# A change to a kernel

A Trainium2 kernel in raw Bass. Each change is traced through the code before it is run; then its result is given, and at the end why.

## The inputs

From the reference program:

~~~python
D_MODEL = 1024
BATCH = 1
SEQ = 256
DEPTH = 1
CHUNK = 64
Q_BLOCK = 128
MEM_LEN = 256
EPS = 1e-6
MLA_HEADS = 4
MLA_Q_RANK = 256
MLA_KV_RANK = 128
MLA_NOPE = 64
MLA_ROPE = 32
MLA_V = 128
ROPE_THETA = 10000.0
FOX_HEADS = 4
FOX_DIM = 64
CHK_HEADS = 4
CHK_DIM = 64
CHK_LEFT = 8
BAND = (CHK_LEFT + 1) * CHUNK
REL_MAX = 128
REL_SIZE = (CHUNK - 1) + REL_MAX + 1
A_WIDTH = MLA_HEADS * MLA_V
B_WIDTH = FOX_HEADS * FOX_DIM
C_WIDTH = CHK_HEADS * CHK_DIM
MIX_WIDTH = A_WIDTH + B_WIDTH + C_WIDTH
IN_SIZES = (MLA_Q_RANK, MLA_KV_RANK, MLA_ROPE,
            B_WIDTH, B_WIDTH, B_WIDTH, FOX_HEADS,
            C_WIDTH, C_WIDTH, C_WIDTH)
IN_WIDTH = sum(IN_SIZES)
IN_SPLIT_POINTS = tuple(int(v) for v in np.cumsum(IN_SIZES)[:-1])
CROSS_HEADS = 4
CROSS_DIM = 128
CROSS_WIDTH = CROSS_HEADS * CROSS_DIM
FFN_HIDDEN = ((-(-(8 * D_MODEL) // 3) + 255) // 256) * 256
DEPTH_2 = 2
N_EVEN = (DEPTH_2 + 1) // 2
N_ODD = DEPTH_2 // 2
GM_GROUPS = 4
GM_CH = D_MODEL // 8
def setup_inputs(seed=0):
    out = dict(first_inputs(seed))
    for name, value in second_inputs(seed + 1).items():
        if name != "x":
            out[name + "_2"] = value
    return out
def setup_inputs(seed=0):
    import zlib
    import numpy as np
    out = dict(_drawn_inputs(seed))
    spreads = {}
    factors = {'norm_cross': 8.0,
     'norm_mem': 6.01,
     'norm_mix_2': 5.898,
     'norm_ffn_2': 38.6,
     'ev_g_v_2': 41.723,
     'ev_b_s_2': 30.842,
     'ev_pool_scale_2': 22.169,
     'od_lam_q1_2': 64.0,
     'od_lam_k1_2': 64.0,
     'od_lam_q2_2': 131.375,
     'od_lam_k2_2': 7.397,
     'od_g_sub_2': 200.0,
     'final_norm_2': 22.5,
     'norm_ffn': 5.046}
    for name, (base, spread) in spreads.items():
        noise = np.random.default_rng([zlib.crc32(name.encode()), seed]).standard_normal(out[name].shape)
        drawn = base * np.exp(spread * noise) if base else spread * noise
        out[name] = jnp.asarray(drawn.astype(out[name].dtype))
    for name, factor in factors.items():
        out[name] = (out[name] * factor).astype(out[name].dtype)
    return out
~~~

## The kernel

This version passes the check below. Parts that the changes do not touch are left out, as marked.

~~~python
from contextlib import ExitStack
import numpy as np
import concourse.bass as bass
from concourse import mybir
P = 128
D = 1024
KT = D // P
T = 256
NB = T // P
EPS = 1e-6
NEG = -1e30
MLA_H, NOPE, ROPE, MLA_V = 4, 64, 32, 128
# ... lines 13 to 18 left out
SUB = 2.0 ** -40
SUB_MAX = 2.0 ** 26
SUM_MAX = 3.4028234663852886e38 * SUB * SUB
# ... lines 22 to 59 left out
def program(nc, d, out, probes=None, upto=99):
    ctx = ExitStack()
    with ctx:
        def sb(name, n, dt=F32):
            return ctx.enter_context(nc.sbuf_tensor(name, [P, n], dt))
        sems = {}
        def sem(name):
            if name not in sems:
                sems[name] = ctx.enter_context(nc.semaphore(name))
            return sems[name]
# ... lines 70 to 81 left out
        def col(name, i=0, n=None):
# ... lines 83 to 92 left out
        def r3(a, n):
            return a.rearrange("p (a b) -> p a b", a=n)
# ... lines 95 to 127 left out
        ffn = Region(start_reuse)
# ... lines 129 to 139 left out
        diag_2 = two.take(D)
# ... lines 141 to 151 left out
        rt3 = r3(three.take(4 * 512), 4)
# ... lines 153 to 160 left out
        diag_3 = three.take(D)
# ... lines 162 to 194 left out
        newton = sb("newton", 32)
        shared = (("HN", NB * D), ("HT", KT * T), ("ring", SLOTS * SLOT))
        with ExitStack() as whole_floats:
            hn_flat, ht_flat, ring = [whole_floats.enter_context(nc.sbuf_tensor(name, [P, n], F32))[:, :] for name, n in shared]
        hn_r, ht_r, ring_r = [sb(f"{name}_rounded", n, F32R)[:, :] for name, n in shared]
        HN = hn_flat.rearrange("p (b n) -> p b n", b=NB)
        HT = ht_flat.rearrange("p (k t) -> p k t", k=KT)
        def norm(src, dst, segs, junk=None):
            return dict(src=src, dst=dst, segs=segs, junk=junk or dst)
        whole = [(0, D)]
        NORMS = {
# ... lines 206 to 225 left out
        ss, rms, rstd = stat[:, 0:76], stat[:, 76:152], stat[:, 152:228]
        def widths(segs):
            groups = []
            for i, (lo, hi) in enumerate(segs):
                if groups and groups[-1][2] == hi - lo:
                    groups[-1][1] += 1
                else:
                    groups.append([i, i + 1, hi - lo])
            return groups
# ... lines 235 to 287 left out
        chunk_no = {name: i for i, name in enumerate(STREAM)}
# ... lines 289 to 301 left out
        def drained(ins, name):
            ins.then_inc(sem(f"drained{tile_no[name] % 8}"), 1)
# ... lines 304 to 311 left out
        act_e = r3(hn_flat[:, 0:512], 2)
        act_l = r3(hn_r[:, 0:512], 2)
        act_h = r3(hn_r[:, 512:1024], 2)
        g2_row = hn_flat[:, 1024:2048]
        hot = hn_flat.rearrange("p (u a t n) -> p u a t n", u=2, a=2, t=GROUP)
# ... lines 317 to 319 left out
        def _(pe):
# ... lines 321 to 326 left out
            def publish(ins, name):
                ins.then_inc(sem(f"filled{tile_no[name] % 8}"), 1)
                return sem(f"filled{tile_no[name] % 8}"), tile_no[name] // 8 + 1
            def rows(chunk, name, src, w, n, nk=KT):
                for b in range(NB):
                    t = claim((name, b))
                    for k in range(nk):
                        mm = pe.matmul(t[:, 0:n], src[:, k, b * P:(b + 1) * P], w[:, k, :],
                                       start=(k == 0), stop=(k == nk - 1))
                    released[chunk] = publish(mm, (name, b))
            def turned(chunk, name, src, w, n):
                for i in range(n // 256):
                    t = claim((name, i))
                    for j in range(2):
                        for k in range(KT):
                            mm = pe.matmul(t[:, j * T:(j + 1) * T], w[:, k, i * 256 + j * P:i * 256 + (j + 1) * P],
                                           src[:, k, :], start=(k == 0), stop=(k == KT - 1))
# ... lines 344 to 351 stand in the diff
                            mm = pe.transpose(t[:, (k - i) * P:(k - i + 1) * P], n["dst"](b)[:, k * P:(k + 1) * P], ident)
                        publish(mm, (norm, b, i))
            def turn_heads(name, src, width, heads):
                for b in range(NB):
                    for i in range(0, heads, 4):
                        t = claim((name, b, i))
                        for h in range(i, i + 4):
                            mm = pe.transpose(t[0:width, (h - i) * P:(h - i + 1) * P],
                                              src[:, b, h * width:(h + 1) * width], ident)
                        publish(mm, (name, b, i))
            def scores(u):
                for half in range(2):
                    t = claim(("s", u["no"], half))
                    for m in range(2):
                        pairs = u["qk"][2 * half + m]
                        for i, (q, k) in enumerate(pairs):
                            mm = pe.matmul(t[:, m * T:(m + 1) * T], q, k, start=(i == 0), stop=(i == len(pairs) - 1))
                    publish(mm, ("s", u["no"], half))
            def turn_probs(u):
                pe.wait_ge(sem("probs"), u["no"] + 1)
                for half in range(2):
                    t = claim(("pt", u["no"], half))
# ... lines 374 to 377 left out
                    publish(mm, ("pt", u["no"], half))
            def values(u):
                pe.wait_ge(sem("probs_turned"), u["no"] + 1)
                t = claim(("o", u["no"]))
# ... lines 382 to 385 left out
                publish(mm, ("o", u["no"]))
            def attention(units):
                scores(units[0])
                scores(units[1])
                for i, u in enumerate(units):
# ... lines 391 to 450 left out
            for i in range(2):
                wait_weights(pe, ("wo", i))
# ... lines 453 to 456 left out
            pe.wait_ge(sem("h_ready"), H_READY["cross"])
# ... lines 458 to 465 left out
            wait_weights(pe, ("wco",))
# ... lines 467 to 476 left out
            pe.wait_ge(sem("h_ready"), H_READY["ffn"])
# ... lines 478 to 483 left out
            down = [claim(("down", b, half)) for b in range(NB) for half in range(2)]
# ... lines 485 to 505 left out
            def experts(l):
                turn(f"peer_{l}")
                pe.wait_ge(sem("h_ready"), H_READY[f"peer_{l}"])
# ... lines 509 to 568 left out
                pe.sem_inc(sem("expert_used"), 1)
# ... lines 570 to 582 left out
            pe.wait_ge(sem("h_ready"), H_READY["mix_0"])
# ... lines 584 to 591 left out
            spread("b_s", diag_2, 4)
# ... lines 593 to 617 left out
            spread("g1_0", hn_flat)
            for i in range(2):
                wait_weights(pe, ("evo", i))
                rows(("evo", i), ("evo", i), HT, r3(weights(("evo", i)), KT), 512)
            experts(0)
            turn("mix_1")
            pe.wait_ge(sem("h_ready"), H_READY["mix_1"])
# ... lines 625 to 635 left out
            spread("g1_1", diag_3)
            for i in range(2):
                wait_weights(pe, ("odo", i))
                rows(("odo", i), ("odo", i), HT, r3(weights(("odo", i)), KT), 512)
            experts(1)
            spread("end2", diag_3)
        @block.scalar
        def _(act):
            own = [0]
            def step(ins):
                own[0] += 1
# ... lines 647 to 668 stand in the diff
                drained(ins, name)
            def stored(name):
                last = name_of_last[0]
                i = tile_no[last]
                act.wait_ge(sem(f"drained{i % 8}"), i // 8 + 1)
                act.sem_inc(sem("stored"), 1)
            name_of_last = [None]
            def put(dst, name, func=ACT.Copy, src=None):
                store(dst, name, func, src)
                name_of_last[0] = name
            def soft(u):
                k = u["no"] % 3
                act.wait_ge(sem("maxima"), u["no"] + 1)
                for m in range(4):
                    ins = act.activation(u["p"][:, m, :], u["s"][:, m, :], ACT.Exp, bias=mx[:, k, m:m + 1], accum_out=sums[:, k, m:m + 1])
                ins.then_inc(sem("probs"), 1)
            def put_probs(u):
                for half in range(2):
                    put(u["pt"][:, 2 * half:2 * half + 2].rearrange("p m a q -> p (m a q)"), ("pt", u["no"], half))
                i = tile_no[("pt", u["no"], 1)]
                act.wait_ge(sem(f"drained{i % 8}"), i // 8 + 1)
                act.sem_inc(sem("probs_turned"), 1)
            def attention(units):
                soft(units[0])
                for i, u in enumerate(units):
# ... lines 694 to 698 left out
            root("mix")
            act.wait_ge(sem("mem_loaded"), 16)
            root("mem")
            act.wait_ge(sem("consts"), 48)
            act.activation(cact[:, :], col("c"), ACT.Silu).then_inc(sem("cact"), 1)
            for b in range(NB):
                put(pa[:, b, :], (("win", 0), b), src=lambda t: t[:, 0:416])
            i = tile_no[(("win", 0), 1)]
            act.wait_ge(sem(f"drained{i % 8}"), i // 8 + 1)
            root("lat")
            for i in range(2):
                put(fqk[:, 2 * i:2 * i + 2].rearrange("p a t -> p (a t)"), (("win", 1), i))
            for b in range(NB):
                put(pc[:, b, :], (("win", 2), b), src=lambda t: t[:, 0:260])
# ... lines 713 to 715 left out
            for b in range(NB):
                put(pe_[:, b, :], (("win", 4), b), src=lambda t: t[:, 0:256])
            stored("win")
            for b in range(NB):
                put(mq[:, b, :], ("mq", b), src=lambda t: t[:, 0:384])
            for half in range(2):
                for b in range(NB):
                    put(mkv[:, b, half * 384:(half + 1) * 384], ("mkv", half, b), src=lambda t: t[:, 0:384])
# ... lines 724 to 730 left out
            for name, dst in (("mq_t", mq_t), ("mk_t", mk_t)):
                for b in range(NB):
                    put(dst[0:QK, :, b * P:(b + 1) * P], (name, b, 0), src=lambda t: r3(t[0:QK, :], 4))
                    i = tile_no[(name, b, 0)]
                    act.wait_ge(sem(f"drained{i % 8}"), i // 8 + 1)
                    act.sem_inc(sem("heads_turned"), 1)
            for b in range(NB):
                put(cross_v[:, b, :], ("cv", b))
            stored("cv")
# ... lines 740 to 747 stand in the diff
            attention(ATT["cross"])
            for b in range(NB):
                put(cross_t[:, :, b * P:(b + 1) * P], ("cross_t", b, 0), src=lambda t: r3(t, 4))
# ... lines 751 to 758 stand in the diff
                put(silu_g[:, i % 2], (("gu", i), 0), ACT.Silu)
# ... lines 760 to 774 stand in the diff
                        put(pq_t[:, s:s + 2].rearrange("p a t -> p (a t)"), (("pq", l, i), j))
                    stored(f"pq_{l}_{i}")
                    for b in range(NB):
                        put(sc[:, 4 * i:4 * i + 4, b, :], (f"sc_{l}", b, i), src=lambda t: r3(t, 4))
                    stored(f"sc_{l}_{i}")
# ... lines 780 to 791 left out
                i = tile_no[("spread", f"g2_{l}", 4)]
                act.wait_ge(sem(f"drained{i % 8}"), i // 8 + 1)
                act.sem_inc(sem("g2_row"), 1)
                with act.Fori(0, TILES // 2) as i:
# ... lines 796 to 803 stand in the diff
                put(vg[:, b, :], (("ev", 1), b), ACT.Gelu)
            stored("vg")
            for b in range(NB):
                put(pl[:, b, :], (("ev", 2), b))
            put(bs_row.rearrange("p a b -> p (a b)"), ("spread", "b_s", 0))
            stored("ev")
            for g in range(0, 4, 2):
# ... lines 811 to 813 left out
                act.sem_inc(sem("pooled"), 1)
            act.wait_ge(sem("v_var"), 1)
            act.activation(bn.rearrange("p (b n) -> p b n", b=2)[:, :, 2:3], bn.rearrange("p (b n) -> p b n", b=2)[:, :, 1:2],
                           ACT.Sqrt, bias=eps).then_inc(sem("v_root"), 1)
            for i in range(0, 8, 4):
# ... lines 819 to 826 stand in the diff
                if i in (1, 3):
                    stored(f"od{i}")
            stored("od")
            act.wait_ge(sem("angles"), 1)
# ... lines 831 to 834 left out
            for a, (name, dst) in enumerate((("dq_t", dq_t), ("dk_t", dk_t))):
                for b in range(NB):
                    for h in (0, 4):
                        put(dst[:, h:h + 4, b * P:(b + 1) * P], (name, b, h), src=lambda t: r3(t, 4))
                        i = tile_no[(name, b, h)]
                        act.wait_ge(sem(f"drained{i % 8}"), i // 8 + 1)
                        act.sem_inc(sem("heads_turned"), 1)
            attention(ATT["diff"])
            act.wait_ge(sem("y_ready"), 2)
            root("sub")
            for i in range(0, 8, 4):
# ... lines 846 to 853 stand in the diff
            def step(ins):
                own[0] += 1
                ins.then_inc(sem("dve_steps"), 1)
            def settle(but=0):
                if own[0] > but:
# ... lines 859 to 876 stand in the diff
                step(dve.tensor_tensor(sq, sq, mean, ALU.mult))
                settle()
                step(dve.tensor_scalar(sq, sq, -0.5, 1.5, ALU.mult, ALU.add))
                settle()
# ... lines 881 to 917 stand in the diff
                        drained(dve.tensor_tensor(part, part, t, ALU.add), name)
                    else:
                        tmp = hn_flat[:, (2 * b + half) * 512:(2 * b + half + 1) * 512]
# ... lines 921 to 929 stand in the diff
                    t = wait_tile(dve, ("s", u["no"], half))
                    dst = u["s"][:, 2 * half:2 * half + 2, :]
                    if u["mask"] is None:
                        ins = dve.tensor_scalar(dst, r3(t, 2), u["scale"], None, ALU.mult)
                    else:
# ... lines 935 to 938 left out
                        ins = dve.scalar_tensor_tensor(out=dst, in0=r3(t, 2), scalar=u["scale"], in1=mask, op0=ALU.mult, op1=ALU.add)
                    drained(ins, ("s", u["no"], half))
                wait_own_tile(("s", u["no"], 1))
                dve.tensor_reduce(mx[:, k, :], u["s"], AX, ALU.max, negate=True).then_inc(sem("maxima"), 1)
            def weigh(u):
                k = u["no"] % 2
                dve.wait_ge(sem("probs"), u["no"] + 1)
                step(dve.reciprocal(rinv[:, k, :], sums[:, u["no"] % 3, :]))
# ... lines 947 to 952 left out
                t = wait_tile(dve, ("o", u["no"]))
                n = 4 * u["dv"]
                if u["kind"] in ("fox", "chk"):
                    dst = u["out"].rearrange("p (a b n) -> p b a n", a=2, b=2)
                    src = t[:, 0:n].rearrange("p (b a n) -> p b a n", a=2, b=2)
                    w = w.rearrange("p (b a) -> p b a", b=2).unsqueeze(3).to_broadcast([P, 2, 2, u["dv"]])
                else:
                    dst = r3(u["out"] if u["kind"] != "diff" else dtmp[:, k, :], 4)
                    src, w = r3(t[:, 0:n], 4), bc(w, u["dv"])
                drained(dve.tensor_tensor(dst, src, w, ALU.mult), ("o", u["no"]))
                if u["kind"] == "diff":
                    wait_own_tile(("o", u["no"]))
                    pair = dtmp[:, k, :].rearrange("p (m h n) -> p h m n", h=2, m=2)
                    step(dve.tensor_tensor(r3(u["out"], 2), pair[:, :, 0, :], pair[:, :, 1, :], ALU.add))
            def attention(units):
                soft(units[0])
                soft(units[1])
                for i, u in enumerate(units):
                    if i + 2 < len(units):
                        dve.wait_ge(sem("probs"), u["no"] + 1)
                        soft(units[i + 2])
                    weigh(u)
                wait_own_tile(("o", units[-1]["no"]))
# ... lines 976 to 978 left out
            def modulation_sum():
# ... lines 980 to 987 left out
                for k in range(KT):
                    for h in range(2):
                        part, wk = acc[:, h * 256:(h + 1) * 256], w[:, k, h * 256:(h + 1) * 256]
                        if k == 0:
                            ins = dve.tensor_scalar(part, wk, cact[:, 0:1], None, ALU.mult)
                        else:
                            settle(1)
                            ins = dve.scalar_tensor_tensor(out=part, in0=wk, scalar=cact[:, k:k + 1], in1=part, op0=ALU.mult, op1=ALU.add)
                        step(ins)
                settle()
                dve.sem_inc(sem("ada_summed"), 1)
                released[name] = (sem("ada_summed"), i + 1)
            def modulation_put():
# ... lines 1001 to 1004 left out
                drained(dve.tensor_tensor(MOD[:, at_:at_ + 4], t[:, 0:4], col("ada_b", at_, 4), ALU.add), name)
# ... lines 1006 to 1017 left out
            def rotate(dst1, dst2, x1, x2, c, s, tmp):
                settle()
                for i, (x, y) in enumerate(((x1, c), (x2, s), (x1, s), (x2, c))):
                    step(dve.tensor_tensor(tmp[i], x, y, ALU.mult))
                settle()
                step(dve.tensor_tensor(dst1, tmp[0], tmp[1], ALU.subtract))
                step(dve.tensor_tensor(dst2, tmp[2], tmp[3], ALU.add))
# ... lines 1025 to 1028 left out
            scale("mix")
            gain("mix", HT, col("norm_mix"))
            dve.wait_ge(sem("masks"), 64)
            for h in range(4):
                step(dve.tensor_tensor(relb[:, :, h, :], relb[:, :, h, :], chunked, ALU.add))
            scale("mem")
            scale("lat")
            lat_g = cols[:, COLS["q_norm"][0]:COLS["q_norm"][0] + 3]
            gain("lat", lat_t, lat_g, nk=3)
            gain("mem", mem_t, col("norm_mem"))
            dve.wait_ge(sem("stored"), STORED["pc"])
            step(dve.tensor_tensor(fz[:, 0], pc[:, :, 256:260], col("f_bias").unsqueeze(1).to_broadcast([P, NB, 4]), ALU.add))
# ... lines 1041 to 1045 left out
            dve.sem_inc(sem("forget_in"), 1)
            dve.wait_ge(sem("stored"), STORED["mla"])
            for b in range(NB):
# ... lines 1049 to 1051 left out
                tmp = [r3(rtmp[:, i, :], 4) for i in range(4)]
                rotate(q[:, :, 64:80], q[:, :, 80:96], q[:, :, 64:80], q[:, :, 80:96], c, s, tmp)
# ... lines 1054 to 1056 left out
                tmp = [rtmp[:, i, 0:16] for i in range(4)]
                rotate(k[:, 0, 64:80], k[:, 0, 80:96], pa[:, b, 384:400], pa[:, b, 400:416], rot[:, b, 0:16], rot[:, b, 16:32], tmp)
# ... lines 1059 to 1062 left out
            dve.sem_inc(sem("roped"), 1)
# ... lines 1064 to 1066 left out
            for b in range(NB):
                step(dve.tensor_scalar(flb[:, b], bc(fz[:, 1, b, :], T), 8.0, None, ALU.mult))
                step(dve.tensor_scalar(nfl[:, b], bc(fz[:, 1, b, :], P), -8.0, None, ALU.mult))
            settle()
            dve.sem_inc(sem("forget"), 1)
            modulation_sum()
            attention(ATT["self"])
# ... lines 1074 to 1082 stand in the diff
            modulation_put()
            attention(ATT["cross"])
# ... lines 1085 to 1092 stand in the diff
                t = wait_tile(dve, (("gu", i), 1))
                ins = dve.tensor_tensor(act_t[:, 2 * i:2 * i + 2, :], r3(silu_g[:, i % 2], 2), r3(t, 2), ALU.mult)
                drained(ins, (("gu", i), 1))
                wait_own_tile((("gu", i), 1))
                dve.sem_inc(sem("act_ready"), 1)
                modulation_sum()
                modulation_put()
            for c in range(6):
# ... lines 1101 to 1113 stand in the diff
                        ins = dve.tensor_tensor(dst[:, b, half * 512:(half + 1) * 512], HN[:, b, half * 512:(half + 1) * 512], t, ALU.mult)
                        if b == NB - 1:
                            drained(ins, ("spread", name, 4 * half))
                        else:
# ... lines 1118 to 1127 stand in the diff
                def best_16(chains):
                    others = len(chains) - 1
                    for op in range(5):
                        for src, rest, v, at_ in chains:
                            settle(others)
                            if op == 0:
                                ins = dve.max(v[:, lo], src)
                            elif op == 1:
                                ins = dve.max_index(at_[:, lo], v[:, lo], src)
                            elif op == 2:
                                ins = dve.match_replace(rest, v[:, lo], src, 4 * NEG)
                            elif op == 3:
                                ins = dve.max(v[:, hi], rest)
                            else:
                                ins = dve.max_index(at_[:, hi], v[:, hi], rest)
                            step(ins)
                    settle()
                for i in range(4):
                    m = slice(4 * i, 4 * i + 4)
# ... lines 1147 to 1150 left out
                    step(dve.tensor_tensor(cand[:, m, 0:16], v0[:, :, 0:1].to_broadcast([P, 4, TOPK]), v1, ALU.add))
                    step(dve.tensor_tensor(cand[:, m, 16:72].rearrange("p m (i j) -> p m i j", j=8),
                                           v0[:, :, 1:8].unsqueeze(3).to_broadcast([P, 4, 7, 8]),
                                           v1[:, :, 0:8].unsqueeze(2).to_broadcast([P, 4, 7, 8]), ALU.add))
                    step(dve.tensor_tensor(cand[:, m, 72:80], v0[:, :, 8:16], v1[:, :, 0:1].to_broadcast([P, 4, 8]), ALU.add))
# ... lines 1156 to 1159 left out
                    q = slice(64 * i, 64 * i + 64)
                    p_ = fin_p[:, q]
                    row, column, whole_p = fin_f[:, 0, q], fin_f[:, 1, q], fin_f[:, 2, q]
# ... lines 1163 to 1166 left out
                    step(dve.tensor_tensor(fin_v[:, m], fin_v[:, m], bc(gsum[:, 0, m], TOPK), ALU.subtract))
# ... lines 1168 to 1170 left out
                    dve.sem_inc(sem("gate_in"), 1)
                    step(dve.tensor_scalar(row, row, -1.0, 0.0, ALU.add, ALU.max))
                    step(dve.scalar_tensor_tensor(out=column, in0=whole_p, scalar=72.0, in1=column, op0=ALU.is_lt, op1=ALU.mult))
                    settle(1)
                    step(dve.scalar_tensor_tensor(out=row, in0=whole_p, scalar=-64.0, in1=row, op0=ALU.add, op1=ALU.max))
# ... lines 1176 to 1180 left out
                    for a in range(2):
                        step(dve.tensor_tensor(r3(eq[:, a], 64), iota[:, 0:TOPK].unsqueeze(1).to_broadcast([P, 64, TOPK]),
                                               bc(fin_f[:, a, q], TOPK), ALU.is_equal))
# ... lines 1184 to 1200 left out
                dve.sem_inc(sem("chosen"), 1)
                for b in range(NB):
# ... lines 1203 to 1205 left out
                    dve.sem_inc(sem("slots"), 1)
                def one_hots(u, at_):
                    for t in range(GROUP):
                        dve.tensor_scalar(hot[:, u, 0, t, :], iota, slots_t[:, 0, bass.ds(at_ + t, 1)], None, ALU.is_equal)
                        ins = dve.tensor_scalar(hot[:, u, 1, t, :], iota, slots_t[:, 1, bass.ds(at_ + t, 1)],
                                                slots_t[:, 2, bass.ds(at_ + t, 1)], ALU.is_equal, ALU.mult)
                    ins.then_inc(sem("hot"), 1)
# ... lines 1213 to 1219 left out
                diagonal(f"g2_{l}", hn_flat, mod(l, 5))
                def high(dst, src):
                    return dve.tensor_copy(dst, src)
                def low(dst, src, h):
                    return dve.tensor_tensor(dst, src, h.bitcast(F32), ALU.subtract)
                def arrived(kind, n, turn=None):
                    s = n % E_SLOTS
                    count = 16 * (l * len(range(s, TILES, E_SLOTS)) + n // E_SLOTS + 1)
                    dve.wait_ge(sem(f"expert_{kind}{s}_arrived"), count if turn is None else turn * (16 * STEP // E_SLOTS) + count)
# ... lines 1229 to 1241 left out
                def expert(j, turn=None, more_u=True, more_v=True):
                    def at_(n, each=1):
                        return n if turn is None else turn * (STEP * each) + n
# ... lines 1245 to 1247 left out
                    g = gates[:, :, bass.ds(n, 1)].rearrange("p t o -> p (t o)") if turn is not None else gates[:, :, j]
# ... lines 1249 to 1269 left out
                    for j in range(STEP):
                        expert(j, i)
                expert(TILES - 2, more_u=False)
                split_base -= 1
                expert(TILES - 1, more_u=False, more_v=False)
# ... lines 1275 to 1288 stand in the diff
            for i in range(3):
                modulation_sum()
                modulation_put()
            modulation_put()
            diagonal("b_s", diag_2, col("b_s"), 4)
# ... lines 1294 to 1305 left out
            dve.sem_inc(sem("v_var"), 1)
            dve.wait_ge(sem("v_root"), 1)
            step(dve.reciprocal(bnv[:, :, 3:4], bnv[:, :, 2:3]))
# ... lines 1309 to 1312 left out
            dve.sem_inc(sem("spatial_in"), 1)
            for g in range(0, 4, 2):
                t = wait_tile(dve, ("mixed", g))
                drained(dve.tensor_tensor(HT[:, 4 + g:6 + g, :], r3(t, 2), bc(col("pool_scale", g, 2), T), ALU.mult), ("mixed", g))
            dve.wait_ge(sem("stored"), STORED["ev"])
            for b in range(NB):
                part = HT[:, 0:4, b * P:(b + 1) * P]
                t = wait_tile(dve, ("spatial", b))
                drained(dve.tensor_tensor(part, r3(t, 4), bc(col("g_v"), P), ALU.mult), ("spatial", b))
                wait_own_tile(("spatial", b))
                step(dve.tensor_tensor(part, part, bs_row, ALU.add))
                settle()
                step(dve.tensor_tensor(part, part, ug_t[:, :, b * P:(b + 1) * P], ALU.mult))
            settle()
# ... lines 1327 to 1333 stand in the diff
            settle()
            for b in range(NB):
                step(dve.tensor_scalar(ang[:, 0, b, :], inv_f, posf[:, b:b + 1], None, ALU.mult))
            settle()
# ... lines 1338 to 1341 left out
            step(dve.tensor_scalar(ang[:, 1], ang[:, 0], float(1 / two_pi), magic, ALU.mult, ALU.add))
# ... lines 1343 to 1345 left out
            for p in (p1, p2, p3):
                step(dve.scalar_tensor_tensor(out=ang[:, 0], in0=ang[:, 1], scalar=-float(p), in1=ang[:, 0], op0=ALU.mult, op1=ALU.add))
# ... lines 1348 to 1350 left out
            step(dve.tensor_scalar(ang[:, 3], ang[:, 0], float(np.pi / 2), None, ALU.add))
# ... lines 1352 to 1354 left out
            step(dve.tensor_tensor(ang[:, 3], ang[:, 3], ang[:, 1], ALU.add))
# ... lines 1356 to 1358 left out
            dve.sem_inc(sem("angles"), 1)
# ... lines 1360 to 1362 left out
            step(dve.tensor_reduce(lam2, lam_p, AX, ALU.add))
            settle()
            dve.sem_inc(sem("lam_in"), 1)
            step(dve.memset(coef, 1.0))
            step(dve.memset(vec[:, 58:59], EPS * SUB * SUB))
            step(dve.tensor_scalar(vec[:, 56:57], col("g_sub"), 1.0 - LAM_INIT, None, ALU.mult))
            scale("mix_1")
            g = mod_gain(col("norm_mix_2", 8, 8), 1, 1)
            gain("mix_1", HT, g, mod(1, 0))
# ... lines 1372 to 1377 left out
            for a in range(2):
                dve.wait_ge(sem("stored"), STORED[f"od{2 * a + 1}"])
                for b in range(NB):
# ... lines 1381 to 1384 left out
                    rotate(y[:, :, 0:32], y[:, :, 32:64], x[:, :, 0:32], x[:, :, 32:64], c, s, [r3(rt3[:, i, :], 16) for i in range(4)])
                settle()
                dve.sem_inc(sem("roped"), 1)
# ... lines 1388 to 1390 left out
            step(dve.tensor_scalar(do, do, -SUB_MAX, None, ALU.max))
            settle()
            dve.sem_inc(sem("y_ready"), 1)
            scale("sub")
# ... lines 1395 to 1401 stand in the diff
            end_rows("end2", HN)
        @block.sync
        def _(sp):
            sp.dma_start(X.rearrange("p b n -> p (b n)"), d["x"]).then_inc(sem("x_loaded"), 16)
            sp.dma_start(cols[:, :], d["cols"]).then_inc(sem("consts"), 16)
            sp.dma_start(ident, d["perm"][:, 0:P]).then_inc(sem("consts"), 16)
            sp.dma_start(iota, d["perm"][:, P:2 * P]).then_inc(sem("consts"), 16)
            def load(i):
                name = STREAM[i]
                if i >= SLOTS:
                    s, v = released[STREAM[i - SLOTS]]
                    sp.wait_ge(s, v)
                sp.dma_start(weights(name), d["stream"][i, :, 0:SIZE.get(name, SLOT)]).then_inc(sem(f"arrived{i % SLOTS}"), 16)
            def load_experts(l):
                for j in range(SLOTS):
                    i = chunk_no[("pq", l, 3)] - j
                    s, v = released[STREAM[i]]
                    sp.wait_ge(s, v)
                base = l * TILES
                def fetch(s, src_u, src_v, scored=None, used=None):
                    if scored is not None:
                        sp.wait_ge(sem("expert_scored"), scored)
                    sp.dma_start(exp_u[:, s, :], src_u).then_inc(sem(f"expert_u{s}_arrived"), 16)
                    if used is not None:
                        sp.wait_ge(sem("expert_used"), used)
                    sp.dma_start(exp_v[:, s, :], src_v).then_inc(sem(f"expert_v{s}_arrived"), 16)
# ... lines 1428 to 1431 left out
                with sp.Fori(0, turns) as i:
# ... lines 1433 to 1438 left out
                sp.wait_ge(sem("expert_used"), (l + 1) * (TILES + 1))
            def load_keys(l):
                sp.dma_start(keys_t.rearrange("p s n -> p (s n)"), d["keys"][l]).then_inc(sem("keys_loaded"), 16)
            load(0)
            sp.dma_start(mem.rearrange("p b n -> p (b n)"), d["mem"]).then_inc(sem("mem_loaded"), 16)
            load(1)
            sp.dma_start(arena[:, 0:3 * 2 * T], d["masks"]).then_inc(sem("masks"), 16)
            sp.dma_start(rot.rearrange("p b n -> p (b n)"), d["rot"]).then_inc(sem("masks"), 16)
            sp.dma_start(relb.rearrange("p b h k -> p (b h k)"), d["rel"]).then_inc(sem("masks"), 16)
            sp.dma_start(pos_i[:, :], d["pos"]).then_inc(sem("masks"), 16)
            for i in range(2, len(STREAM)):
# ... lines 1450 to 1456 stand in the diff
                    sp.dma_start(probes[k_], src_.rearrange("p b n -> p (b n)")).then_inc(sem("dbg"), 16)
                    sp.wait_ge(sem("dbg"), 16 * [1, 2, 3, 5, 4][k_])
                if name == ("evs",):
                    sp.wait_ge(sem("x_ready"), X_READY["end1"])
                    sp.dma_start(pool_mat.rearrange("p s g t -> p (s g t)"), d["pool"]).then_inc(sem("pool_mat"), 16)
                    sp.dma_start(tri_2, d["masks"][:, 4 * T:4 * T + P]).then_inc(sem("pool_mat"), 16)
                if name == ("evs",):
                    load_keys(0)
                if name == ("od", SLOTS):
                    sp.wait_ge(sem("x_ready"), X_READY["peer_0"])
# ... lines 1467 to 1470 left out
                if name == ("pq", 0, 3):
                    sp.dma_start(causal_3.rearrange("p b k -> p (b k)"), d["masks"][:, 0:2 * T]).then_inc(sem("consts3"), 16)
                    sp.dma_start(inv_f, d["inv_f"]).then_inc(sem("consts3"), 16)
                    sp.dma_start(lam_in.rearrange("p a n -> p (a n)"), d["lam"]).then_inc(sem("consts3"), 16)
            sp.wait_ge(sem("x_ready"), X_READY["end2"])
            for b in range(NB):
# ... lines 1477 to 1483 stand in the diff
def _tiles(w):
    k, n = w.shape
    return w.reshape(k // P, P, n).transpose(1, 0, 2).reshape(P, -1)
def _layout(a):
# ... lines 1488 to 1490 left out
    w_in, ckv, gu, down = m["w_in"][0], m["w_ckv"][0], m["w_gu"][0], m["w_down"][0]
    ev, od = m["ev_w_in_2"][0], m["od_w_in_2"][0]
    for i, name in enumerate(STREAM):
        kind, j = name[0], name[1] if len(name) > 1 else 0
        c = slice(512 * j, 512 * j + 512)
# ... lines 1496 to 1503 left out
        elif kind == "wo":
# ... lines 1505 to 1507 left out
        elif kind == "wco":
# ... lines 1509 to 1511 left out
        elif kind == "down":
            t = _tiles(down[512 * j:min(512 * j + 512, FFN)])
# ... lines 1514 to 1519 left out
        elif kind == "evo":
# ... lines 1521 to 1549 left out
    for g, w in enumerate(WINDOWS):
        for t in range(T):
            lo = max(0, t + 1 - w)
# ... lines 1553 to 1580 left out
~~~

## The check

Each version is built for the chip and then run in the instruction-level simulator with its race detector on. The run must end, and the outputs must be finite and agree with the reference within bounds. A version can fail by a data race, a semaphore race, a deadlock, NaN or inf, wrong values, a read of memory that it has not written, or a refusal by the build. The simulator fills memory that was never written with NaN and refuses most reads of bytes that still belong to an earlier tile.

## Change 1, to the kernel above

~~~diff
--- before.py
+++ after.py
@@ -344,8 +344,8 @@
                     released[chunk] = publish(mm, (name, i))
             def turn(norm, nk=KT, src=None, waits=True):
                 n = NORMS[norm]
-                pe.wait_ge(sem("normed"), n["no"] + 1)
                 for b in range(NB):
+                    pe.wait_ge(sem("normed"), NB * n["no"] + b + 1)
                     for i in range(0, nk, 4):
                         t = claim((norm, b, i))
                         for k in range(i, min(i + 4, nk)):
@@ -647,22 +647,23 @@
                 ins.then_inc(sem("act_steps"), 1)
             def settle():
                 act.wait_ge(sem("act_steps"), own[0])
-            def root(name):
+            def root(name, x=None):
                 n = NORMS[name]
+                ns = len(n["segs"])
                 for b in range(NB):
+                    if x is not None:
+                        act.wait_ge(sem("x_ready"), X_READY[x] - NB + b + 1)
+                    c = n["col"] + b * ns
                     for i, (lo, hi) in enumerate(n["segs"]):
-                        c = n["col"] + b * len(n["segs"]) + i
-                        step(act.activation(n["junk"](b)[:, lo:hi], n["src"](b)[:, lo:hi], ACT.Square, accum_out=ss[:, c:c + 1]))
-                settle()
-                ns = len(n["segs"])
-                groups = widths(n["segs"])
-                for b in range(NB):
-                    for g, (i, j, width) in enumerate(groups):
-                        c = n["col"] + b * ns
+                        step(act.activation(n["junk"](b)[:, lo:hi], n["src"](b)[:, lo:hi], ACT.Square, accum_out=ss[:, c + i:c + i + 1]))
+                    settle()
+                    for i, j, width in widths(n["segs"]):
                         ins = act.activation(rms[:, c + i:c + j], ss[:, c + i:c + j], ACT.Sqrt, bias=vec[:, 58:59] if name == "sub" else eps,
                                              scale=1.0 / width)
-                        if b == NB - 1 and g == len(groups) - 1:
+                        if j == ns:
                             ins.then_inc(sem("rooted"), 1)
+                        else:
+                            step(ins)
             def store(dst, name, func=ACT.Copy, src=None):
                 t = wait_tile(act, name)
                 ins = act.activation(dst, t if src is None else src(t), func)
@@ -740,8 +741,7 @@
             attention(ATT["self"])
             act.wait_ge(sem("y_ready"), 1)
             root("y")
-            act.wait_ge(sem("x_ready"), X_READY["wo"])
-            root("cross")
+            root("cross", "wo")
             for i in range(2):
                 put(cross_q[:, 2 * i:2 * i + 2].rearrange("p a t -> p (a t)"), ("wcq", i))
             stored("wcq")
@@ -751,8 +751,7 @@
                 i = tile_no[("cross_t", b, 0)]
                 act.wait_ge(sem(f"drained{i % 8}"), i // 8 + 1)
                 act.sem_inc(sem("heads_turned"), 1)
-            act.wait_ge(sem("x_ready"), X_READY["wco"])
-            root("ffn")
+            root("ffn", "wco")
             for i in range(FT // 2):
                 if i >= 2:
                     act.wait_ge(sem("act_ready"), i - 1)
@@ -760,15 +759,13 @@
                 t = tile_no[(("gu", i), 0)]
                 act.wait_ge(sem(f"drained{t % 8}"), t // 8 + 1)
                 act.sem_inc(sem("silu"), 1)
-            act.wait_ge(sem("x_ready"), X_READY["down"])
-            root("end1")
+            root("end1", "down")
             def experts(l):
                 def gate_exp(i):
                     act.wait_ge(sem("gate_in"), 4 * l + i + 1)
                     act.activation(chosen_h[:, 2, 2 * i:2 * i + 2], fin_v[:, 4 * i:4 * i + 4].rearrange("p (h b) k -> p h b k", b=NB), ACT.Exp)\
                        .then_inc(sem("gate_exp"), 1)
-                act.wait_ge(sem("x_ready"), X_READY[f"mix_{l}"])
-                root(f"peer_{l}")
+                root(f"peer_{l}", f"mix_{l}")
                 for i in range(4):
                     for j in range(2):
                         s = 4 * i + 2 * j
@@ -796,8 +793,7 @@
                     for a in range(2):
                         act.wait_ge(sem("expert_scored"), i * 2 + (l * TILES + a + 1))
                         act.activation(act_e[:, a, :], ps[:, 4 + a, 0:T], ACT.Gelu).then_inc(sem("expert_act"), 1)
-            act.wait_ge(sem("x_ready"), X_READY["end1"])
-            root("mix_0")
+            root("mix_0", "end1")
             for i in range(2):
                 put(ug_t[:, 2 * i:2 * i + 2].rearrange("p a t -> p (a t)"), (("ev", 0), i), ACT.Gelu)
             for b in range(NB):
@@ -819,8 +815,7 @@
                 put(diag_2[:, i * P:(i + 4) * P], ("spread", "g1_0", i))
             stored("g1_0")
             experts(0)
-            act.wait_ge(sem("x_ready"), X_READY["peer_0"])
-            root("mix_1")
+            root("mix_1", "peer_0")
             for i in range(6):
                 for b in range(NB):
                     put(proj[:, b, i * 512:(i + 1) * 512], (("od", i), b))
@@ -846,8 +841,7 @@
                 put(rt3.rearrange("p a n -> p (a n)")[:, i * P:(i + 4) * P], ("spread", "g1_1", i))
             stored("g1_1")
             experts(1)
-            act.wait_ge(sem("x_ready"), X_READY["peer_1"])
-            root("end2")
+            root("end2", "peer_1")
         @block.vector
         def _(dve):
             own = [0]
@@ -859,18 +853,17 @@
                     dve.wait_ge(sem("dve_steps"), own[0] - but)
             def bc(a, n):
                 return a.unsqueeze(2).to_broadcast([a.shape[0], a.shape[1], n])
-            def scale(name):
+            def scale_block(name, b):
                 n = NORMS[name]
-                dve.wait_ge(sem("rooted"), n["no"] + 1)
-                a, b_ = n["col"], n["col"] + 2 * len(n["segs"])
-                r = rstd[:, a:b_]
-                step(dve.reciprocal(r, rms[:, a:b_]))
-                mean, sq = newton[:, 0:b_ - a], newton[:, 16:16 + b_ - a]
+                ns = len(n["segs"])
+                dve.wait_ge(sem("rooted"), NB * n["no"] + b + 1)
+                c = slice(n["col"] + b * ns, n["col"] + (b + 1) * ns)
+                r = rstd[:, c]
+                step(dve.reciprocal(r, rms[:, c]))
+                mean, sq = newton[:, 16 * b:16 * b + ns], newton[:, 16 * b + 8:16 * b + 8 + ns]
                 e = EPS * SUB * SUB if name == "sub" else EPS
-                ns = len(n["segs"])
-                for b in range(NB):
-                    for i, j, width in widths(n["segs"]):
-                        step(dve.tensor_scalar(mean[:, b * ns + i:b * ns + j], ss[:, a + b * ns + i:a + b * ns + j], 1.0 / width, e, ALU.mult, ALU.add))
+                for i, j, width in widths(n["segs"]):
+                    step(dve.tensor_scalar(mean[:, i:j], ss[:, c][:, i:j], 1.0 / width, e, ALU.mult, ALU.add))
                 settle()
                 step(dve.tensor_tensor(sq, r, r, ALU.mult))
                 settle()
@@ -881,37 +874,41 @@
                 step(dve.tensor_tensor(r, r, sq, ALU.mult))
                 settle()
                 if name == "sub":
-                    step(dve.scalar_tensor_tensor(out=rstd[:, a:b_], in0=ss[:, a:b_], scalar=SUM_MAX, in1=rstd[:, a:b_], op0=ALU.is_le, op1=ALU.mult))
+                    step(dve.scalar_tensor_tensor(out=r, in0=ss[:, c], scalar=SUM_MAX, in1=r, op0=ALU.is_le, op1=ALU.mult))
                     settle()
-                for b in range(NB):
-                    for i, (lo, hi) in enumerate(n["segs"]):
-                        c = n["col"] + b * len(n["segs"]) + i
-                        ins = dve.tensor_scalar(n["dst"](b)[:, lo:hi], n["src"](b)[:, lo:hi], rstd[:, c:c + 1], None, ALU.mult)
-                        if b == NB - 1 and i == len(n["segs"]) - 1:
-                            ins.then_inc(sem("normed"), 1)
-                        else:
-                            step(ins)
+                for i, (lo, hi) in enumerate(n["segs"]):
+                    ins = dve.tensor_scalar(n["dst"](b)[:, lo:hi], n["src"](b)[:, lo:hi], r[:, i:i + 1], None, ALU.mult)
+                    if i == ns - 1:
+                        ins.then_inc(sem("normed"), 1)
+                    else:
+                        step(ins)
+            def scale(name, blocks=range(NB)):
+                for b in blocks:
+                    scale_block(name, b)
             def gain(name, dst, g, shift=None, nk=KT):
                 ins = None
                 for b in range(NB):
                     for i in range(0, nk, 4):
                         j = min(i + 4, nk)
                         t = wait_tile(dve, (name, b, i))
-                        part = dst[:, i:j, b * P:(b + 1) * P]
-                        ins = dve.tensor_tensor(part, r3(t[:, 0:(j - i) * P], j - i), bc(g[:, i:j], P), ALU.mult)
+                        if shift is None:
+                            part = dst[:, i:j, b * P:(b + 1) * P]
+                            ins = dve.tensor_tensor(part, r3(t[:, 0:(j - i) * P], j - i), bc(g[:, i:j], P), ALU.mult)
+                        else:
+                            for k in range(i, j):
+                                ins = dve.tensor_scalar(dst[:, k, b * P:(b + 1) * P], t[:, (k - i) * P:(k - i + 1) * P], g[:, k:k + 1],
+                                                        shift[:, k:k + 1], ALU.mult, ALU.add)
+                                if k < j - 1:
+                                    step(ins)
                         drained(ins, (name, b, i))
                 wait_own_tile((name, b, i))
-                if shift is not None:
-                    for b in range(NB):
-                        part = dst[:, :, b * P:(b + 1) * P]
-                        step(dve.tensor_tensor(part, part, bc(shift, P), ALU.add))
-                    settle()
+                settle()
                 dve.sem_inc(sem("h_ready"), 1)
             def wait_own_tile(name):
                 i = tile_no[name]
                 dve.wait_ge(sem(f"drained{i % 8}"), i // 8 + 1)
-            def add_to_x(tiles, row=None):
-                for (b, half), name in tiles:
+            def add_to_x(tiles, row=None, norm=None):
+                for n, ((b, half), name) in enumerate(tiles):
                     t = wait_tile(dve, name)
                     part = X[:, b, half * 512:(half + 1) * 512]
                     if row is None:
@@ -921,9 +918,13 @@
                         drained(dve.tensor_tensor(tmp, t, row[:, half * 512:(half + 1) * 512], ALU.mult), name)
                         wait_own_tile(name)
                         step(dve.tensor_tensor(part, part, tmp, ALU.add))
-                wait_own_tile(name)
-                settle()
-                dve.sem_inc(sem("x_ready"), 1)
+                    if half == 1:
+                        for tile_ in range(n + 1):
+                            wait_own_tile(tiles[tile_][1])
+                        settle()
+                        dve.sem_inc(sem("x_ready"), 1)
+                        if b == 0:
+                            scale_block(norm, 0)
             def soft(u):
                 k = u["no"] % 3
                 for half in range(2):
@@ -1074,9 +1075,9 @@
             dve.sem_inc(sem("y_ready"), 1)
             scale("y")
             gain("y", HT, col("out_norm"))
-            add_to_x([((b, i), (("wo", i), b)) for i in range(2) for b in range(NB)])
+            add_to_x([((b, i), (("wo", i), b)) for i in range(2) for b in range(NB)], norm="cross")
             modulation_put()
-            scale("cross")
+            scale("cross", [1])
             modulation_sum()
             gain("cross", HT, col("norm_cross"))
             modulation_sum()
@@ -1085,8 +1086,8 @@
             dve.sem_inc(sem("cross_out"), 1)
             modulation_sum()
             modulation_put()
-            add_to_x([((b, half), ("wco", b, half)) for b in range(NB) for half in range(2)])
-            scale("ffn")
+            add_to_x([((b, half), ("wco", b, half)) for b in range(NB) for half in range(2)], norm="ffn")
+            scale("ffn", [1])
             gain("ffn", HT, col("norm_ffn"))
             for i in range(FT // 2):
                 dve.wait_ge(sem("silu"), i + 1)
@@ -1101,13 +1102,13 @@
                 modulation_sum()
                 if c < 4:
                     modulation_put()
-            add_to_x([((b, half), ("down", b, half)) for b in range(NB) for half in range(2)])
+            add_to_x([((b, half), ("down", b, half)) for b in range(NB) for half in range(2)], norm="end1")
             for _ in range(2):
                 modulation_put()
             diagonal("end1", diag_f, col("final_norm"))
-            scale("end1")
+            scale("end1", [1])
             def end_rows(name, dst):
-                dve.wait_ge(sem("normed"), NORMS[name]["no"] + 1)
+                dve.wait_ge(sem("normed"), NB * NORMS[name]["no"] + NB)
                 for half in range(2):
                     t = wait_tile(dve, ("spread", name, 4 * half))
                     for b in range(NB):
@@ -1118,10 +1119,10 @@
                             step(ins)
                 settle()
                 wait_own_tile(("spread", name, 4))
-                dve.sem_inc(sem("x_ready"), 1)
+                dve.sem_inc(sem("x_ready"), NB)
             end_rows("end1", X)
             def experts(l):
-                scale(f"peer_{l}")
+                scale(f"peer_{l}", [1])
                 g = mod_gain(col("norm_ffn_2", 8 * l, 8), l, 4)
                 gain(f"peer_{l}", HT, g, mod(l, 3))
                 lo, hi = slice(0, 8), slice(8, 16)
@@ -1275,14 +1276,14 @@
                 dve.wait_ge(sem("expert_used"), (l + 1) * (TILES + 1))
                 for b in range(NB):
                     for half in range(2):
-                        tmp = hn_flat[:, half * 512:(half + 1) * 512]
+                        tmp = diag_3[:, half * 512:(half + 1) * 512]
                         settle()
                         step(dve.tensor_tensor(tmp, ps[:, 2 * b + half, :], g2_row[:, half * 512:(half + 1) * 512], ALU.mult))
                         settle()
                         part = X[:, b, half * 512:(half + 1) * 512]
                         step(dve.tensor_tensor(part, part, tmp, ALU.add))
-                settle()
-                dve.sem_inc(sem("x_ready"), 1)
+                    settle()
+                    dve.sem_inc(sem("x_ready"), 1)
             scale("mix_0")
             g = mod_gain(col("norm_mix_2", 0, 8), 0, 1)
             gain("mix_0", HT, g, mod(0, 0))
@@ -1327,7 +1328,7 @@
             dve.sem_inc(sem("h_ready"), 1)
             diagonal("g1_0", hn_flat, mod(0, 2))
             dve.wait_ge(sem("stored"), STORED["g1_0"])
-            add_to_x([((b, i), (("evo", i), b)) for i in range(2) for b in range(NB)], diag_2)
+            add_to_x([((b, i), (("evo", i), b)) for i in range(2) for b in range(NB)], diag_2, "peer_0")
             experts(0)
             dve.wait_ge(sem("consts3"), 48)
             step(dve.tensor_copy(posf, pos_i[:, :]))
@@ -1395,7 +1396,8 @@
             gain("sub", HT, vec[:, 56:57].to_broadcast([P, 8]))
             diagonal("g1_1", diag_3, mod(1, 2))
             dve.wait_ge(sem("stored"), STORED["g1_1"])
-            add_to_x([((b, i), (("odo", i), b)) for i in range(2) for b in range(NB)], rt3.rearrange("p a n -> p (a n)"))
+            add_to_x([((b, i), (("odo", i), b)) for i in range(2) for b in range(NB)],
+                     rt3.rearrange("p a n -> p (a n)"), "peer_1")
             experts(1)
             diagonal("end2", diag_3, col("final_norm_2"))
             scale("end2")
@@ -1450,7 +1452,7 @@
                 name = STREAM[i]
                 if probes and name in (("evs",), ("pq", 0, 0), ("od", 0), ("odo", 0), ("pq", 1, 0)):
                     k_ = {("evs",): 0, ("pq", 0, 0): 1, ("od", 0): 2, ("pq", 1, 0): 3, ("odo", 0): 4}[name]
-                    sp.wait_ge(sem("x_ready"), [4, 5, 6, 7, 6][k_])
+                    sp.wait_ge(sem("x_ready"), [8, 10, 12, 14, 12][k_])
                     if k_ == 4:
                         sp.wait_ge(sem("y_ready"), 2)
                     src_ = do if k_ == 4 else X
@@ -1477,7 +1479,7 @@
                 sp.dma_start(out[0, b * P:(b + 1) * P, :], HN[:, b, :]).then_inc(sem("written"), 16)
             sp.wait_ge(sem("written"), 16 * NB)
 H_READY = {n: i + 1 for i, n in enumerate(("mix", "lat", "mem", "y", "cross", "ffn", "mix_0", "even_y", "peer_0", "mix_1", "sub", "peer_1"))}
-X_READY = {n: i + 1 for i, n in enumerate(("wo", "wco", "down", "end1", "mix_0", "peer_0", "mix_1", "peer_1", "end2"))}
+X_READY = {n: NB * (i + 1) for i, n in enumerate(("wo", "wco", "down", "end1", "mix_0", "peer_0", "mix_1", "peer_1", "end2"))}
 STORED = {n: i + 1 for i, n in enumerate(("pc", "win", "mla", "cv", "wcq", "vg", "ev", "g1_0", *(f"{n}_0_{i}" for i in range(4) for n in ("pq", "sc")),
                                           "od1", "od3", "od", "g1_1", *(f"{n}_1_{i}" for i in range(4) for n in ("pq", "sc"))))}
 SPREADS = {n: i for i, n in enumerate(("end1", "b_s", "g1_0", "g2_0", "g1_1", "g2_1", "end2"))}
~~~

### Trace

1. The hunks, in the diff's order.
 - PE `turn`: the wait on `normed` moves inside the block loop, at `NB * no + b + 1`.
 - ACT `root`: takes `x`, and does per block Square, settle, Sqrt and `rooted` (now two per norm). Its callers pass the `x_ready` key.
 - DVE `scale_block`/`scale`: per-block `rstd`, `newton`, `normed`.
 - `gain`: the shift becomes eight fused `tensor_scalar` ops per block; `settle()` is added before `h_ready`.
 - `add_to_x`: one `x_ready` per block, and it runs `scale_block(norm, 0)` in the middle.
 - Callers use `scale(name, [1])`; `end_rows` waits `2*no+2` and adds `NB` to `x_ready`.
 - `experts` tail: `tmp` moves from `hn_flat` to `diag_3`; `x_ready` once per block.
 - `X_READY` doubles; the probe constants double.

2. Counts of `x_ready`. wo gives 1, 2; wco 3, 4; down 5, 6; `end_rows("end1")` jumps 6 to 8; evo 9, 10; the `experts(0)` tail 11, 12; odo 13, 14; the `experts(1)` tail 15, 16; end2 18. The table gives wo=2, wco=4, down=6, end1=8, mix_0=10, peer_0=12, mix_1=14, peer_1=16, end2=18. ACT waits `X_READY[x] - NB + b + 1`: for `root("cross", "wo")` 1 then 2, for `root("mix_0", "end1")` 7 then 8 (both met by the jump), for `root("end2", "peer_1")` 15 then 16. SP waits on table values, and the probes 8, 10, 12, 14, 12 agree. All increments come from DVE in its order. The counts close.

3. Counts of `rooted` and `normed`. In `root`, the group with `j == ns` is the last one, so there is one increment per block. For two segments of unequal width the first group is stepped and the second increments. `scale_block` waits `2*no+b+1`, and its last segment increments `normed` once per block. Does a second norm slip between block 0 and block 1? After each `add_to_x(..., norm=...)` the next scale call is the same norm with `[1]`: cross, ffn, end1, and peer_0/peer_1 through `experts`. None intervenes.

4. Deadlock inside `add_to_x`? For wo the order is (0,0), (1,0), (0,1), (1,1). At n=2, `half == 1` and `b=0`: DVE waits its own drains of tiles 0 to 2, raises `x_ready` to 1, and enters `scale_block("cross", 0)`, waiting for `rooted`. ACT has finished `root("y")`, which needs only `y_ready` and precedes these tiles. It then waits for 1, computes block 0, and waits for 2 on block 1. DVE gets block 0's `rooted`, leaves, adds tile 3, and raises 2. For wco and down the order is (0,0), (0,1), (1,0), (1,1), so n=1 triggers. For evo, ACT's previous work is `stored("g1_0")`, which DVE already waited for; the first statement run in ACT's `experts` is the root. odo is the same with `g1_1`. No cycle.

5. PE side: could `turn("cross")` now block ahead of a tile DVE needs? DVE's `modulation_put()` stood between `add_to_x` and `scale("cross")` and still stands before block 1. In the old code any modulation tile it took had to be issued before PE's wait on `normed`; that PE order and the tile numbering are unchanged, and the new waits are no stronger than the old one. Closed.

6. HN during the early block 0. `HN_rounded` is allocated after `whole_floats` closes, with the same sizes in the same order, so it is evidently meant to share bytes with `HN`. With a row, `tmp = hn_flat[:, (2 * b + half) * 512:...]`. At n=2 of evo, tmp is columns 512..1023; its read by the stepped add is covered by `settle()` before `x_ready`. The remaining tile (1,1) uses 1536..2047, in block 1, while ACT's junk or DVE's result for block 0, where these lie in HN, use 0..1023. Block 1's Square comes only after the second increment. The spread's reads of `hn_flat` ended before `stored` reached g1_0. X is likewise split by block. The NORMS lines are left out, so explicit junk buffers cannot be read; with `junk or dst` the default is per block.

7. `experts` tail. After b=0, `x_ready` is 11 and ACT may write HN block 0 for mix_1 while DVE handles b=1. The old tmp at `hn_flat[:, 0:1024]` would collide, and the diff moves it. `g2_row = hn_flat[:, 1024:2048]` is still read for b=1; ACT touches block 1 only after 12, raised after a `settle()`. So that read is safe.

8. Is `diag_3` free in the tail? It is its own `three.take(D)`, disjoint from other takes of that region, where `causal_3`, `inv_f` and `lam_in` presumably sit. Overlap with expert buffers depends on omitted allocation lines. However `expert_used` has reached `(l+1)*(TILES+1)`, so expert reads are over, ACT stands at `x_ready`, and PE stands at `normed`. For l=1, PE's read of `diag_3` for g1_1 is ordered by `stored`. Afterwards `diagonal("end2", diag_3, ...)` follows the final `settle()`. Each tmp is written before it is read, with settles between. No conflict is shown.

9. `newton` has 32 columns. Block b takes `16b..16b+ns` and `16b+8..16b+8+ns`; the old slices `0:2*ns` and `16:16+2*ns` already required ns at most 8, so block 1 ends at 32 at most. Within a block, settles separate the stages. `ss` is settled on ACT before Sqrt, whose last instruction raises `rooted`.

10. The new `gain` operands: one PSUM tensor input `t`, scalars `g[:, k:k+1]` and `shift[:, k:k+1]`, output in SBUF. The Trainium skill's VectorE page lets an instruction read `[P, 1]` scalars if both share a dtype; its PSUM page limits tensor inputs from PSUM to one and does not count pointer scalars. `one_hots` has the same two-AP form. Is `shift` read too early? MOD is written with `drained`, and later tiles of that residue are claimed only after that drain; the `mod_gain` lines that compute `g` from the same MOD are left out. The values were put many tiles before, so PE's claim and publish carry the order.

11. `drained` now rises on the last of four reads of a tile. The PSUM page says VectorE's queue is strict FIFO, and `end_rows` releases a tile on the last of its reads as well. Before `h_ready`, `settle()` covers the stepped ops and `wait_own_tile` the last one. Arithmetic is unchanged in meaning: `t*g + shift`.

12. `sem_inc(sem("x_ready"), NB)` adds 2 at once. The skill's general rule speaks of compute increments of 1, but this is a sequencer-style increment by an argument, and whether the builder restricts it is not printed. It is preceded by `settle()` and `wait_own_tile`, so its ordering is sound.

13. Weighing: no counted wait disagrees and no cycle appears. The riskiest new access is ACT's Square into HN block 0 while DVE finishes block 1, closed by the move of `tmp` to `diag_3` and by the block split of `hn_flat`. What remains uncertain is the omitted NORMS and region lines. The forecast is a pass.

Verdict before the run: it passes the check (chance of passing: 82 in 100).

### Result

The version passed the check.

## Why change 1 passed

A near version failed with a data race:

~~~text
RaceCondition: Single-core race (core 0)
WRITE(HN) without proper synchronization with prior op WRITE(HN) which is Activation instruction #363, but this WRITE is only synchronized with Activation instructions through #362.
Prior Instruction I-4214 : ACT Activation wait:S[x_ready]>=11 out=[dt.float32@HN_set:[[2048, 128], [1, 1024]], dt.float32@stat_set+24:[[240, 128], [1, 1]]] in=[dt.float32@X_set:[[2048, 128], [1, 1024]], 0, 1, 0] func=ActivationFunctionType.Square  update:S[act_steps]++1
[cut]
~~~

From that version to this one:

~~~diff
--- before.py
+++ after.py
@@ -1277,5 +1277,5 @@
                 for b in range(NB):
                     for half in range(2):
-                        tmp = hn_flat[:, half * 512:(half + 1) * 512]
+                        tmp = diag_3[:, half * 512:(half + 1) * 512]
                         settle()
                         step(dve.tensor_tensor(tmp, ps[:, 2 * b + half, :], g2_row[:, half * 512:(half + 1) * 512], ALU.mult))
~~~

The place most likely to break was the tail of `experts(l)`. The change raises `x_ready` once per block there, so at l=0 the first increment makes it 11 while DVE still has block 1 to add. ACT's `root("mix_1", "peer_0")` waits for `X_READY["peer_0"] - NB + b + 1` = 11 for block 0 and then writes its Square junk.

In the near version `tmp` was `hn_flat[:, half * 512:(half + 1) * 512]`, columns 0..1023 of HN, for both blocks. The message names the ACT Square with `wait:S[x_ready]>=11`, writing 1024 columns of HN from its start, and a later WRITE to HN not ordered after it. The other instruction is cut; it is likely the DVE product into `tmp` for block 1.

The line that keeps this version right is `tmp = diag_3[:, half * 512:(half + 1) * 512]`. Block 1's scratch then avoids HN block 0. The remaining HN read, `g2_row = hn_flat[:, 1024:2048]`, lies in block 1, which ACT writes only after `x_ready` reaches 12, raised after `settle()`.

The rule comes from the message and the code: a semaphore raised earlier orders only what came before it. Before the change, one increment after both blocks protected the shared scratch.

The trace in hindsight. The forecast was right, and step 7 decided it: "The old tmp at `hn_flat[:, 0:1024]` would collide, and the diff moves it". The near version's message confirms that collision at count 11.

One clause of step 8 is too wide: "PE stands at `normed`" fits l=0, where `turn("mix_1")` follows, but after `experts(1)` PE goes on to `spread("end2", diag_3)`, whose wait is left out. Steps 6 and 8 rested on left-out lines: the NORMS junk buffers, the regions behind `diag_3`, and what "presumably" sits beside it. Steps 5 and 10 leaned on left-out modulation lines, and step 12 left the builder's view of `sem_inc(sem("x_ready"), NB)` open. The pass settles these for the simulator and build only; on the chip they are not run.

To carry over. When one completion signal is split into one per block, check every scratch buffer and operand that the producer still uses for later blocks against what the consumer may write after the first signal.
